# A change to a kernel

A Trainium2 kernel in raw Bass. Each change is traced through the code before it is run; then its result is given, and at the end why.

## The inputs

From the reference program:

~~~python
D_MODEL = 1024
BATCH = 1
SEQ = 512
DEPTH = 1
DEC_BATCH = 8
DEC_SEQ = 4
PAST_LEN = 1024
PAGE_SIZE = 128
NSA_HEADS = 16
NSA_GROUPS = 4
NSA_HPG = NSA_HEADS // NSA_GROUPS
NSA_DK = D_MODEL // NSA_HEADS
CMP_BLOCK = 32
CMP_STRIDE = 16
CMP_HID = 4 * NSA_DK
SEL_BLOCK = 64
N_SEL = 16
WINDOW = 512
FORCE_BONUS = 1e4
N_KV_SLOTS = 4
DIFF_HEADS = 8
DIFF_DD = D_MODEL // (2 * DIFF_HEADS)
DIFF_DV = 2 * DIFF_DD
D_FF = 4 * D_MODEL
NUM_BUCKETS = 32
MAX_DISTANCE = 128
Q_BLOCK = 128
EPS = 1e-6
NEG_INF = -1e30
TINY = 1e-30
SPLIT_SIZES = (NSA_HEADS * NSA_DK, 6 * NSA_GROUPS * NSA_DK, 3 * NSA_HEADS,
               2 * DIFF_HEADS * DIFF_DD, 2 * DIFF_HEADS * DIFF_DD, DIFF_HEADS * DIFF_DV,
               D_MODEL, D_MODEL)
SPLIT_POINTS = tuple(int(v) for v in np.cumsum(SPLIT_SIZES)[:-1])
N_IN = int(sum(SPLIT_SIZES))
kernel_name = "nsa_diffattn_gated_hybrid_step"
~~~

The reference program's inputs, by name, type and shape:

~~~text
x_prompt: float32 [1, 512, 1024]
x_sample: float32 [8, 4, 1024]
cache_nsa_kv: float32 [1, 80, 128, 4, 4, 64]
cache_diff_kv: float32 [1, 80, 128, 2, 8, 128]
cache_nsa_win: float32 [1, 8, 512, 2, 4, 64]
page_table: int32 [8, 8]
rel_bias_table: float32 [32, 24]
attn_norm: float32 [1, 1024]
w_in: float32 [1, 1024, 7728]
nsa_q_gain: float32 [1, 64]
nsa_k_gain: float32 [1, 64]
cmp_pe_k: float32 [1, 32, 64]
cmp_w1_k: float32 [1, 2048, 256]
cmp_w2_k: float32 [1, 256, 64]
cmp_pe_v: float32 [1, 32, 64]
cmp_w1_v: float32 [1, 2048, 256]
cmp_w2_v: float32 [1, 256, 64]
diff_q_gain: float32 [1, 64]
diff_k_gain: float32 [1, 64]
lambda_q1: float32 [1, 64]
lambda_k1: float32 [1, 64]
lambda_q2: float32 [1, 64]
lambda_k2: float32 [1, 64]
diff_subln: float32 [1, 128]
w_o: float32 [1, 1024, 1024]
mlp_norm: float32 [1, 1024]
w_up: float32 [1, 1024, 4096]
w_down: float32 [1, 4096, 1024]
~~~

## The kernel

This version passes the check below. Parts that the changes do not touch are left out, as marked.

~~~python
import math
from contextlib import ExitStack
import numpy as np
import concourse.bass as bass
from concourse import mybir
from concourse.alu_op_type import AluOpType as ALU
F32 = mybir.dt.float32
F32R = mybir.dt.float32r
I32 = mybir.dt.int32
ACT = mybir.ActivationFunctionType
AX = mybir.AxisListType
P = 128
D_MODEL = 1024
SEQ = 512
# ... lines 15 to 20 left out
HEADS, GROUPS, DK = 16, 4, 64
HPG = HEADS // GROUPS
KVW = GROUPS * DK
CMP_BLOCK, CMP_STRIDE, CMP_HID = 32, 16, 256
# ... lines 25 to 27 left out
DHEADS, DD, DV = 8, 64, 128
D_FF = 4 * D_MODEL
# ... lines 30 to 32 left out
TINY = 1e-30
# ... lines 34 to 36 left out
QT = SEQ // P
TT = QT + 1
CW = 512
# ... lines 40 to 43 left out
class Chain:
    def __init__(self, eng, sem, base=0):
        self.eng, self.sem, self.base, self.n = eng, sem, base, 0
    def __call__(self, ins):
        self.n += 1
        ins.then_inc(self.sem, 1)
        self.eng.wait_ge(self.sem, self.base + self.n)
class Space:
    def __init__(self, nc, ctx, stage):
        self.nc, self.ctx, self.stage, self.sems = nc, ctx, stage, []
        ctx.callback(self.clear)
    def sb(self, name, shape, dt=F32):
        return self.ctx.enter_context(self.nc.sbuf_tensor(f"{self.stage}_{name}", shape, dt))
    def ctx_sb(self, ctx, name, shape, dt=F32):
        return ctx.enter_context(self.nc.sbuf_tensor(f"{self.stage}_{name}", shape, dt))
    def ps(self, name, shape):
        return self.ctx.enter_context(self.nc.psum_tensor(f"{self.stage}_{name}", shape, F32))
    def sem(self, name):
        self.sems.append(self.nc.alloc_semaphore(f"{self.stage}_{name}"))
        return self.sems[-1]
# ... lines 64 to 66 left out
class Shared:
    def __init__(self, nc, ctx):
        s = Space(nc, ctx, "all")
        self.space = s
        self.big = s.sb("big", [P, 2, KT * CW])
        self.ident = s.sb("ident", [P, P])
        self.table = s.sb("table", [1, DEC_B * N_PAGES], I32)
        self.ident_in, self.table_in, self.small_in = s.sem("ident_in"), s.sem("table_in"), s.sem("small_in")
        self.w1_in = [s.sem(f"w1_in{k}") for k in range(2)]
        self.w1_hi, self.w1_lo, self.pages_in = s.sem("w1_hi"), s.sem("w1_lo"), s.sem("pages_in")
        self.h_in = [s.sem(f"h_in{u}") for u in range(HEADS_AT_ONCE)]
        self.consts_in, self.q_in, self.kc_in = s.sem("consts_in"), s.sem("q_in"), s.sem("kc_in")
        self.sel_in = [s.sem(f"sel_in{k}") for k in range(N_PAGES)]
        self.win_in = [s.sem(f"win_in{k}") for k in range(WINDOW // P)]
        self.dk_in = [s.sem(f"dk_in{k}") for k in range(KEY_PAGES)]
    def weights(self, ctx):
# ... lines 83 to 85 left out
        self.lo = s.ctx_sb(ctx, "lo", [P, 2, KT * CW], F32R)
        self.pe_t = s.ctx_sb(ctx, "pe_t", [P, 2, 2 * KT])
        self.w2 = s.ctx_sb(ctx, "w2", [P, 2, 2, DK])
        self.k_gain = s.ctx_sb(ctx, "k_gain", [P, DK])
# ... lines 90 to 96 stand in the diff
        self.con = s.ctx_sb(ctx, "con", [P, C_ALL])
        self.selw = s.ctx_sb(ctx, "selw", [CMPS, N_SLC])
        self.b_nsa = s.ctx_sb(ctx, "b_nsa", [P, DECW])
        self.b_win = s.ctx_sb(ctx, "b_win", [P, WINDOW + DEC_T])
# ... lines 101 to 107 stand in the diff
    sp.dma_start(a.con[:], d["decode_constants"]).then_inc(g.consts_in, 16)
    sp.dma_start(a.selw[:], d["select_weights"]).then_inc(g.consts_in, 16)
    for b in range(2):
        rows = slice(ROWS * b, ROWS * (b + 1))
# ... lines 112 to 148 left out
    return bass.AP(tensor=ap.tensor, offset=ap.offset, ap=[[0, n]] + [list(x) for x in ap.ap][-1:])
# ... lines 150 to 164 left out
    return bass.AP(tensor=t.tensor, offset=t.offset, ap=[[BROW, HEADS + DHEADS], [1, BROW]])
def bias_strips(d, first, n):
    t = d["kc_s"]
    return bass.AP(tensor=t.tensor, offset=t.offset + first * BROW + BTOP - 384, ap=[[BROW, n], [-1, P], [1, STRIP]])
def project(nc, d, shared):
    with ExitStack() as ctx:
# ... lines 171 to 176 left out
        ident = shared.ident
# ... lines 178 to 236 left out
        def _(sp):
            for t in range(QT):
                sp.dma_start(x[:, t, :], d["x_prompt"][t * P:(t + 1) * P, :]).then_inc(x_in[t], 16)
            sp.dma_start(ident[:], d["ident"]).then_inc(shared.ident_in, 16)
# ... lines 241 to 262 left out
            pages = shared.first[:].rearrange("p (j e) -> p j e", j=CMP_STRIDE)
            n_normed = 0
            for n, (c, t) in enumerate(units):
                if t == 0 and FIRST_PAGES <= c < FIRST_PAGES + 8:
# ... lines 267 to 271 left out
                    for i in PAGE_ORDER[2 * (c - FIRST_PAGES):2 * (c - FIRST_PAGES) + 2]:
                        page_load(nc, sp, shared, d, pages, 0, i).then_inc(shared.pages_in, 16)
# ... lines 274 to 295 left out
                for dst, src in dests(c, t):
                    sp.dma_start(dst, src).then_inc(stored[n % 3], 16)
# ... lines 298 to 301 left out
        def _(act):
            def square(t):
# ... lines 304 to 306 left out
                nc.scalar.activation(squares[:], x[:, t, :], ACT.Square, accum_out=ssum[:, t:t + 1]).then_inc(x_sq, 1)
            def high_parts(k):
                act.wait_ge(x_turned, k + 1)
                nc.scalar.activation(xh[:, k, :], pt[:, k % 2, :], ACT.Copy, scale=gain[:, k:k + 1]).then_inc(x_hi, 1)
# ... lines 311 to 318 left out
            for half in range(2):
                k = slice(KH * half, KH * (half + 1))
                act.wait_ge(first_in[half], 16)
                nc.scalar.activation(wh[:, 0, k, :], w[:, 0, k, :], ACT.Copy).then_inc(first_hi, 1)
            act.wait_ge(x_rstd, 1)
            nc.scalar.activation(rstd[:], ssum[:], ACT.Sqrt).then_inc(x_sq, 1)
            def split(c):
# ... lines 326 to 328 left out
                nc.scalar.activation(wh[:, c % 2, :, :], w[:, c % 2, :, :], ACT.Copy).then_inc(w_hi, 1)
# ... lines 330 to 334 left out
            nc.scalar.activation(wgh[:], wg[:], ACT.Copy).then_inc(w_hi, 1)
            act.wait_ge(x_rstd, 2)
            n_sq = 0
            for n, (c, t) in enumerate(units):
# ... lines 339 to 341 left out
                if (c, t) == (NC - 1, QT):
                    act.wait_ge(tile_done, n + 1)
                    act.wait_ge(shared.w1_in[0], 16)
                    nc.scalar.activation(shared.hi[:, 1, :], shared.big[:, 1, :], ACT.Copy).then_inc(shared.w1_hi, 1)
# ... lines 346 to 355 left out
                if kind == "gate":
# ... lines 357 to 359 left out
                    nc.scalar.activation(y[0:rws, n % 3, 0:cols], ps[0:rws, t, 0:cols],
                                         ACT.Sigmoid, scale=rstd[0:rws, t:t + 1]).then_inc(bank_free[t], 1)
# ... lines 362 to 364 left out
        def _(dve):
# ... lines 366 to 452 left out
        def _(pe):
# ... lines 454 to 521 left out
def compress(nc, d, shared):
    with ExitStack() as ctx:
# ... lines 524 to 536 left out
        ident, gain = shared.ident, shared.k_gain
# ... lines 538 to 547 left out
        turned, x_hi, x_lo = s.sem("turned"), s.sem("x_hi"), s.sem("x_lo")
        wrapped_hi, wrapped_lo, half_done = s.sem("wrapped_hi"), s.sem("wrapped_lo"), s.sem("half_done")
        hid_mm, hid_ready, hid_turned, row_mm = s.sem("hid_mm"), s.sem("hid_ready"), s.sem("hid_turned"), s.sem("row_mm")
        squared, summed, rooted, step_sem, out_ready = (
# ... lines 552 to 566 left out
        def _(sp):
# ... lines 568 to 602 left out
        def _(act):
# ... lines 604 to 617 left out
            def gelu(n):
                if n >= 2:
                    act.wait_ge(row_mm, n - 1)
                for ht in range(2):
                    act.wait_ge(hid_mm, 2 * n + ht + 1)
                    nc.scalar.activation(hid[:, n % 2, ht, :], ph[:, 2 * (n % 2) + ht, :], ACT.Gelu_apprx_tanh,
                                         bias=pe_h[:, 2 * (n % 2) + ht:2 * (n % 2) + ht + 1]).then_inc(hid_ready, 1)
# ... lines 625 to 643 left out
            for k in range(2):
                for jh in range(2):
                    i = BANKS + 2 * k + jh
                    act.wait_ge(turned, i + 1)
                    nc.scalar.activation(xph[k][:, 4 * jh:4 * jh + 4, 0:P], pt[:, i % 2, :].rearrange("p (j c) -> p j c", j=4),
                                         ACT.Copy).then_inc(x_hi, 1)
# ... lines 650 to 656 left out
        def _(dve):
            step = Chain(dve, step_sem)
# ... lines 659 to 672 left out
            def lay_out(v):
# ... lines 674 to 680 left out
                if v >= 2:
                    dve.wait_ge(turned, 4 * (v - 1) if v < HALVES + 2 else BANKS + v - HALVES - 1)
# ... lines 683 to 698 left out
            def rows(n):
# ... lines 700 to 707 left out
                nc.vector.tensor_reduce(stat[0:r, 0, :], sq[0:r, :].rearrange("p (g e) -> p g e", e=DK),
                                        AX.X, ALU.add).then_inc(summed, 1)
                dve.wait_ge(summed, n + 1)
                nc.vector.tensor_scalar(stat[0:r, 0, :], stat[0:r, 0, :], 1.0 / DK, EPS, ALU.mult, ALU.add).then_inc(summed, 1)
# ... lines 712 to 739 left out
            for k in range(2):
# ... lines 741 to 743 left out
                dve.wait_ge(turned, i + 1)
# ... lines 745 to 749 left out
        def _(pe):
# ... lines 751 to 764 left out
            def turn(v, g):
# ... lines 766 to 772 left out
                ins.then_inc(turned, 1)
            def turn_prompt(k, jh):
# ... lines 775 to 782 left out
                ins.then_inc(turned, 1)
# ... lines 784 to 856 left out
            def hidden_turned(k):
# ... lines 858 to 861 left out
                ins.then_inc(turned, 1)
# ... lines 863 to 869 left out
HEADS_AT_ONCE = 4
LAM_INIT = 0.8 - 0.6 * math.exp(-0.3 * 0)
def lambda_steps(nc, dve, act_exp_done, lam, lv, step, ready):
# ... lines 873 to 875 left out
    nc.vector.tensor_reduce(lam[:, 1:3], lv[:, 0:2, :], AX.X, ALU.add).then_inc(ready, 1)
# ... lines 877 to 879 left out
def load_head(sp, d, g, h, u):
    tok = lambda ap: ap.rearrange("(t p) c -> p t c", p=P)
    cols = lambda slot: bass.ds(h * P + slot * 1024, P)
    dq, dk, dv, dstrip = head_places(g)
    for dst, src in ((dq[:, u, :, :], tok(d["qd"][0:SEQ, cols(0)])), (dk[:, u, :, :], tok(d["diff_p"][:, cols(0)])),
                     (dv[:, u, :, :], tok(d["diff_p"][:, cols(1)])),
                     (dstrip[:, u, :], d["toep"][bass.ds(h + HEADS, 1), :, 0:SEQ].rearrange("h p x -> (h p) x"))):
        sp.dma_start(dst, src).then_inc(g.h_in[u], 16)
def head_places(g):
    parts = [x.rearrange("p (u c) -> p u c", u=HEADS_AT_ONCE) for x in
             (g.big[:, 0, 0:2048], g.big[:, 0, 2048:4096], g.big[:, 1, 0:2048], g.big[:, 1, 2048:4096])]
    dq, dk, dv = (x.rearrange("p u (t c) -> p u t c", t=QT) for x in parts[0:3])
    return dq, dk, dv, parts[3]
def prompt_attention(nc, d, shared):
    with ExitStack() as ctx:
# ... lines 895 to 902 left out
        strip = s.sb("strip", [P, 2, HPG, STRIP])
        gates = s.sb("gates", [P, 2, QT, HPG * 3])
        dq, dk, dv, dstrip = head_places(shared)
        q_t = s.sb("q_t", [P, 2, SEQ])
# ... lines 907 to 918 stand in the diff
        osq = s.sb("osq", [P, DHEADS, DV])
        ssum = s.sb("ssum", [P, QT * DHEADS])
        ident = shared.ident
        lam, gain = shared.ahead.lam, shared.ahead.gain
        lv = s.sb("lv", [P, 4, DD])
        ps_s = s.ps("ps_s", [P, 4, CW])
        ps_t = s.ps("ps_t", [P, 2, CW])
        ps_o = s.ps("ps_o", [P, 2, CW])
        consts_in, begun, begun_keys = s.sem("consts_in"), s.sem("begun"), s.sem("begun_keys")
        g_in = [s.sem(f"g_in{u}") for u in range(2)]
        h_in = shared.h_in
        keys_mm, q_copied, k_copied = s.sem("keys_mm"), s.sem("q_copied"), s.sem("k_copied")
# ... lines 931 to 936 stand in the diff
        o_sq, o_root, ob_ready, ob_out = s.sem("o_sq"), s.sem("o_root"), s.sem("ob_ready"), s.sem("ob_out")
        block = ctx.enter_context(nc.Block())
        HP = HPG // 2
        DU, DM = QT, QT
        NU, NM = HP * QT * 3, HP * QT
        N_BASE, M_BASE = DHEADS * DU, DHEADS * DM
        G_LOADS, H_LOADS = 12, 4
        class Unit:
            def __init__(self, lhs, rhs, bias, width, values, out, clamp, m, br, nbr):
                self.lhs, self.rhs, self.bias, self.width, self.values, self.out = lhs, rhs, bias, width, values, out
                self.clamp, self.m, self.br, self.nbr = clamp, m, br, nbr
        HALF = [slice(DK * x, DK * (x + 1)) for x in range(2)]
        def group_units(u, m0):
            out = []
            for hp in range(HP):
                for t in range(QT):
                    m = m0 + QT * hp + t
                    lhs = [q_t[x, hp, P * t:P * (t + 1)] for x in HALF]
# ... lines 955 to 957 left out
                    two = [strip[:, u, 2 * hp + x, :] for x in range(2)]
                    cb = [x[:, c0:c0 + CMP_STRIDE * (CHP - 1) + 1:CMP_STRIDE] for x in two]
                    sb = [x[:, first:SEQ] for x in two]
                    o = lambda br: [ps_o[:, m % 2, DK * (3 * x + br):DK * (3 * x + br + 1)] for x in range(2)]
                    out.append(Unit(lhs, [kc_t[x, :] for x in HALF], cb, CHP, [vc[:, u, :]], o(0), 1e29, m, 0, 3))
                    out.append(Unit(lhs, [ks_t[x, 0:n] for x in HALF], sb, n, [vs[:, u, k, :] for k in range(t + 1)],
                                    o(1), 3e38, m, 1, 3))
# ... lines 965 to 975 stand in the diff
            for j, name in enumerate(("lambda_q1", "lambda_k1", "lambda_q2", "lambda_k2")):
                sp.dma_start(lv[:, j, :], spread(d[name], P)).then_inc(consts_in, 16)
            sp.dma_start(gain[:], spread(d["diff_subln"], P)).then_inc(consts_in, 16)
            def tok(ap):
                return ap.rearrange("(t p) c -> p t c", p=P)
            def load_group(g, u):
# ... lines 982 to 990 left out
                for dst, src in pairs:
                    sp.dma_start(dst, src).then_inc(g_in[u], 16)
            load_group(0, 0)
            load_group(1, 1)
            for h in range(HEADS_AT_ONCE, DHEADS):
                sp.wait_ge(combined, DM * (h - HEADS_AT_ONCE + 1) + 2)
                load_head(sp, d, shared, h, h % HEADS_AT_ONCE)
            constant_loads(sp, d, shared)
            pair_rows(sp, d, shared, 0)
            pages = page_values(sp, d, shared, 0)
# ... lines 1001 to 1007 stand in the diff
                sp.dma_start(tok(d["oa"][0:SEQ, HPG * DK * g:HPG * DK * (g + 1)]), oa[:, g % 2, :, :]).then_inc(oa_out[g % 2], 16)
                if g + 2 < GROUPS:
                    load_group(g + 2, g % 2)
            for u in range(2):
                sp.wait_ge(oa_out[u], 48)
            for t in range(QT):
                sp.wait_ge(ob_ready, t + 1)
                sp.dma_start(d["ob"][P * t:P * (t + 1), :], ob[:, t, :, :].rearrange("p h e -> p (h e)")).then_inc(ob_out, 16)
            sp.wait_ge(ob_out, 16 * QT)
        @block.gpsimd
        def _(pool):
            pool.wait_ge(combined, 2 * DM + 2)
            pool.dma_start(d["win_s"][:, 0:WINDOW - DEC_T, :], d["cache_win"][:, DEC_T:WINDOW, :]).then_inc(window_kept, 16)
            pool.wait_ge(combined, M_BASE + 2)
            step = Chain(pool, pool_step)
            for t in range(QT):
# ... lines 1024 to 1028 left out
                step(nc.gpsimd.tensor_scalar(ssum[:, DHEADS * t:DHEADS * (t + 1)], osq[:, :, 0], 1.0 / DV, EPS, ALU.mult, ALU.add))
                step(nc.gpsimd.tensor_tensor(ob[:, t, :, :], ob[:, t, :, :], gain[:].unsqueeze(1).to_broadcast([P, DHEADS, DV]),
                                             ALU.mult))
            nc.gpsimd.nop().then_inc(o_sq, 1)
            pool.wait_ge(window_kept, 16)
# ... lines 1034 to 1048 stand in the diff
                for hp in range(2):
                    for t in range(QT):
                        ins = pe.transpose(ps_s[:, 2 * hp, P * t:P * (t + 1)], q[:, u, t, P * hp:P * (hp + 1)], ident[:])
                    ins.then_inc(keys_mm, 1)
                    for t in range(QT):
# ... lines 1054 to 1060 stand in the diff
                pe.wait_ge(q_copied, DHEADS + 2 * g + 2)
                pe.wait_ge(k_copied, DHEADS + 3 * g + 3)
            def scores(x, j, n):
                pe.wait_ge(scored, 2 * n + 2)
                for a in range(2):
                    ins = pe.matmul(ps_s[:, 2 * (j % 2) + a, 0:x.width], x.lhs[a], x.rhs[a], start=True, stop=True)
                ins.then_inc(scores_mm, 1)
# ... lines 1068 to 1074 stand in the diff
                    ins.then_inc(turned, 1)
            def values(x, j, n, m0):
# ... lines 1077 to 1083 stand in the diff
                                        stop=k == len(x.values) - 1)
                ins.then_inc(values_mm, 1)
            def run(units, n0, m0, setup):
                for j in range(0, len(units) + 3, 2):
                    setup(j)
                    if j < len(units):
                        for x in (j, j + 1):
                            scores(units[x], x, n0 + x)
                    for x in (j - 2, j - 1):
                        if 0 <= x < len(units):
# ... lines 1094 to 1106 stand in the diff
                    if j in (0, NU):
                        turn_group(j // NU, 2 * i + j // NU, 16 * G_LOADS * i + 16 * G_LOADS, n0 + j, n0 + (j - 2 if j else 0))
                run(GROUP_PASS, n0, M_BASE + 2 * NM * i, next_group)
        @block.scalar
        def _(act):
            act.wait_ge(lam_dot, 1)
            nc.scalar.activation(lam[:, 1:3], lam[:, 1:3], ACT.Exp).then_inc(lam_exp, 1)
            def exps(x, j, n):
                for a in range(2):
                    act.wait_ge(scored, 2 * n + a + 5)
                    nc.scalar.activation(sc[:, j % 4, a, 0:x.width], sc[:, j % 4, a, 0:x.width], ACT.Exp, scale=-1.0,
# ... lines 1118 to 1125 stand in the diff
                for j in range(len(units) + 2):
                    setup(j)
                    if j < len(units):
# ... lines 1129 to 1140 stand in the diff
                        for hp in range(2):
                            act.wait_ge(keys_mm, 10 * i + 2 * DHEADS + 5 * (j // NU) + 2 * hp + 1)
                            nc.scalar.activation(q_t[:, hp, :], ps_s[:, 2 * hp, :], ACT.Copy).then_inc(q_copied, 1)
                run(GROUP_PASS, N_BASE + 2 * NU * i, next_group)
            act.wait_ge(o_sq, 1)
            nc.scalar.activation(ssum[:], ssum[:], ACT.Sqrt).then_inc(o_root, 1)
        @block.vector
        def _(dve):
            nc.vector.nop().then_inc(scored, 4)
            nc.vector.nop().then_inc(combined, 2)
            nc.vector.nop().then_inc(turned, 8)
            nc.vector.nop().then_inc(values_mm, 2)
            for k in range(2):
                nc.vector.nop().then_inc(p_copied[k], 1)
                nc.vector.nop().then_inc(oa_out[k], 16)
            step = Chain(dve, step_sem)
            dve.wait_ge(consts_in, 80)
            lambda_steps(nc, dve, lam_exp, lam, lv, step, lam_dot)
            step(nc.vector.tensor_scalar(gain[:], gain[:], 1.0 - LAM_INIT, None, ALU.mult))
            step(nc.vector.memset(maps[:], 1.0))
            step(nc.vector.tensor_copy(maps[:, 1:2], lam[:, 0:1]))
# ... lines 1162 to 1176 stand in the diff
                dve.wait_ge(probs, 2 * n + 2)
                out = coef[:, x.m % 4, 0:width]
                chain(nc.vector.tensor_scalar(out.rearrange("p (h b) -> p h b", h=2), rsum[:, x.m % 8, :, 0:width // 2],
                                              TINY, None, ALU.max))
                chain(nc.vector.reciprocal(out, out))
                chain(nc.vector.tensor_tensor(out, out, weights, ALU.mult))
            def group_scales(x, n, chain):
                u, hp, t = x.m // NM, x.m % NM // QT, x.m % QT
# ... lines 1185 to 1204 stand in the diff
                    setup(j)
                    if j < len(units):
                        score(units[j], j, n0 + j)
                    if 2 <= j < len(units) + 2:
                        copy(units[j - 2], j - 2, n0 + (j - 2))
                    if 3 <= j < len(units) + 3 and units[j - 3].br == units[j - 3].nbr - 1:
                        scale(units[j - 3], n0 + (j - 3))
                    if j >= LAG:
# ... lines 1213 to 1227 stand in the diff
                    if j in (0, NU):
                        u = j // NU
                        for k, dst in enumerate((ks_t, kw_t)):
                            dve.wait_ge(keys_mm, 10 * i + 2 * DHEADS + 5 * u + 2 * k + 2)
                            nc.vector.tensor_copy(dst[:], ps_s[:, 2 * k + 1, :]).then_inc(k_copied, 1)
                        dve.wait_ge(keys_mm, 10 * i + 2 * DHEADS + 5 * u + 5)
                        nc.vector.tensor_copy(kc_t[:], ps_t[:, 0, 0:CHP]).then_inc(k_copied, 1)
                        dve.wait_ge(oa_out[u], 16 * i + 16)
                run(GROUP_PASS, N_BASE + 2 * NU * i, next_group, lambda x, n: group_scales(x, n, chain),
                    lambda x, n: combine_group(x, n, chain))
            done += 4 * GROUPS * NM
            step = Chain(dve, step_sem, done)
            dve.wait_ge(o_root, 1)
# ... lines 1241 to 1291 left out
def decode_attention(nc, d, shared):
    with ExitStack() as ctx:
        s = Space(nc, ctx, "de")
        sel = shared.big[:].rearrange("p b (k e) -> p b k e", k=N_PAGES)
        ahead = shared.ahead
# ... lines 1297 to 1303 stand in the diff
        sel_n, win_n = (new_rows[FEW_ROWS, x, :].rearrange("p (b e) -> p b e", b=2) for x in range(2))
        dk_n, dv_n = new_rows[KEY_ROWS, :, :], new_rows[VALUE_ROWS, :, :]
        vc = s.sb("vc", [P, KVW])
        gates = s.sb("gates", [P, 3])
# ... lines 1308 to 1322 left out
        part = s.sb("part", [P, CW])
        o_n = s.sb("o_n", [P, DK])
        o_d = s.sb("o_d", [P, DV])
        table, ident = shared.table, shared.ident
        ps_t = s.ps("ps_t", [P, 3, CW])
        ps_s = s.ps("ps_s", [P, 2, CW])
# ... lines 1329 to 1332 left out
        begun, begun_pe = s.sem("begun"), s.sem("begun_pe")
# ... lines 1334 to 1338 left out
        turned, few_mm, few_read, scores_mm, scored = (
            s.sem(n) for n in ("turned", "few_mm", "few_read", "scores_mm", "scored"))
        copied = {"act": s.sem("copied_act"), "dve": s.sem("copied_dve")}
        max_ready, probs, coef_ready = s.sem("max_ready"), s.sem("probs"), s.sem("coef_ready")
# ... lines 1343 to 1346 left out
        step_sem = s.sem("dve_step")
        block = ctx.enter_context(nc.Block())
        STEPS = decode_steps()
        N = len(STEPS)
# ... lines 1351 to 1355 left out
        for x, (kind, a, b) in enumerate((("sel", 0, 4), ("sel", 4, 8), ("win", 0, 4), ("dif", 0, 4), ("dif", 4, 8))):
# ... lines 1357 to 1366 left out
        after = lambda table, n: {g + n: i for g, i in table.items()}
# ... lines 1368 to 1384 left out
        level = [owner[:g + 1].count(owner[g]) for g in range(N)]
# ... lines 1386 to 1402 left out
        def _(sp):
# ... lines 1404 to 1420 left out
            def load_k(pages, i, k):
                n = N_PAGES * i + k - KEY_PAGES
                if n >= 0:
                    sp.wait_ge(turned, AT[n // N_PAGES, "dif", n % N_PAGES, 3] + 1)
# ... lines 1425 to 1431 stand in the diff
                    sp.wait_ge(diff_mm, i)
                new = slice(2 * DEC_T * i, 2 * DEC_T * (i + 1))
                sp.dma_start(dv_n, d["diff_s"][new, 1024:2048].rearrange("(b t) e -> t b e", b=2)).then_inc(dv_n_in, 16)
                load_v(pages, i, 0)
                load_v(pages, i, 1)
                if not last:
                    sp.wait_ge(q_turned, i + 1)
                    sp.wait_ge(turned, AT[i, "cmp", 0, 0] + 1)
# ... lines 1440 to 1459 left out
                if not last:
# ... lines 1461 to 1463 left out
                    pages = following
        @block.gpsimd
        def _(pool):
            for i in pairs:
# ... lines 1468 to 1473 left out
                for b in range(2):
                    for half in range(2):
                        row = ROWS * b + 32 * half + 16 * half
                        pool.dma_start(d["ob"][at + DEC_T * b:at + DEC_T * (b + 1), 512 * half:512 * (half + 1)]
                                       .rearrange("t (h e) -> h t e", e=DV), o_d[row:row + 16, :]).then_inc(diff_stored, 16)
# ... lines 1479 to 1481 left out
        def _(pe):
            def stand():
                pe.sem_inc(begun_pe, 1)
            def turn(g):
                i, kind, k, m = STEPS[g]
                bank = ps_t[:, g % 3, :]
                if kind in ("sel", "win"):
                    src, arrived = (sel, sel_in) if kind == "sel" else (win, win_in)
# ... lines 1490 to 1494 left out
                elif kind in ("sel_n", "win_n", "dif_n"):
                    src = {"sel_n": sel_n, "win_n": win_n, "dif_n": dk_n}[kind]
# ... lines 1497 to 1509 left out
                elif kind == "dif":
                    n = N_PAGES * i + k
                    if m == 0:
                        pe.wait_ge(dk_in[n % KEY_PAGES], 32 * (n // KEY_PAGES) + 32)
# ... lines 1514 to 1537 left out
                ins.then_inc(turned, 1)
            def multiply(g):
                i, kind, k, m = STEPS[g]
                tile = slot[:, g % 3, :]
                pe.wait_ge(copied[owner[g]], level[g])
                ins = None
                if kind in ("sel", "win", "sel_n", "win_n", "cmp", "dif", "dif_n"):
                    bank, at = score_place(i, kind, k)
# ... lines 1546 to 1557 left out
                    elif (kind, k, m) in (("sel", 0, 0), ("sel", 4, 0), ("win", 0, 0), ("dif", 0, 0), ("dif", 4, 0)):
                        before = NG * i + GROUP_OF[kind, k] - 1
                        if before > 0:
                            pe.wait_ge(scored, before)
                    for x in range(2):
                        for b in range(2):
                            lhs = qdb[:, 2 * m + x, b, :] if kind in ("dif", "dif_n") else qb[:, x, b, :]
# ... lines 1565 to 1573 left out
                    if (kind, k, m) in LAST:
                        ins.then_inc(scores_mm, 1)
# ... lines 1576 to 1647 left out
        def _(act):
            def exp(i, kind, tile, n):
                act.wait_ge(max_ready, 4 * i + n)
                nc.scalar.activation(tile, tile, ACT.Exp, scale=-1.0, bias=nm[:, kind, 3:4],
                                     accum_out=rs[:, kind:kind + 1]).then_inc(probs, 1)
            for g in range(TAIL):
                if g < N and owner[g] == "act":
                    act.wait_ge(turned, g + 1)
# ... lines 1656 to 1670 left out
        def _(dve):
            step = Chain(dve, step_sem)
            def stand():
                dve.sem_inc(begun, 1)
            def lowest(kind, piece, out, in0, in1, last=None):
                stand()
                ins = nc.vector.tensor_tensor_reduce(out=out, in0=in0, in1=in1, scale=-1.0, scalar=3e38 if kind else 1e29,
                                                     op0=ALU.add, op1=ALU.min,
                                                     accum_out=nm[:, kind, piece:piece + 1])
# ... lines 1680 to 1685 left out
            def read(i, x):
                n = NG * i + x
                dve.wait_ge(scores_mm, n + 1)
                bank = ps_s[:, n % 2, :]
# ... lines 1690 to 1824 left out
HALF = D_FF // 2
# ... lines 1826 to 1828 left out
def finish(nc, d, shared):
    with ExitStack() as ctx:
# ... lines 1831 to 1845 left out
        ident = shared.ident
# ... lines 1847 to 1850 left out
        h_in, consts_in = s.sem("h_in"), s.sem("consts_in")
# ... lines 1852 to 1854 left out
        merged, turned, t_hi, t_lo = s.sem("merged"), s.sem("turned"), s.sem("t_hi"), s.sem("t_lo")
# ... lines 1856 to 1860 left out
        step_sem, zeroed, y_zeroed, second_part = (s.sem(n) for n in ("dve_step", "zeroed", "y_zeroed", "second_part"))
# ... lines 1862 to 1865 left out
        NU = HALF // 256
# ... lines 1867 to 1878 left out
        def _(sp):
            def load(n):
                if n >= 2:
                    sp.wait_ge(w_split, n - 1)
                src, k = piece(n)
# ... lines 1884 to 1895 left out
            for t in range(TT):
                src = d["x_prompt"][P * t:P * (t + 1), :] if t < QT else d["x_sample"]
# ... lines 1898 to 1906 left out
        def _(pool):
# ... lines 1908 to 1916 left out
        def _(act):
# ... lines 1918 to 1971 left out
        def _(dve):
# ... lines 1973 to 2068 left out
        def _(pe):
            def turn(u):
# ... lines 2071 to 2075 left out
                src = places[u % 4] if u < len(units) else places[u % 2]
# ... lines 2077 to 2191 left out
    for name, shape, _ in OUTPUTS:
# ... lines 2193 to 2196 left out
~~~

## The check

Each version is built for the chip and then run in the instruction-level simulator with its race detector on. The run must end, and the outputs must be finite and agree with the reference within bounds. A version can fail by a data race, a semaphore race, a deadlock, NaN or inf, wrong values, a read of memory that it has not written, or a refusal by the build. The simulator fills memory that was never written with NaN and refuses most reads of bytes that still belong to an earlier tile.

## Change 1, to the kernel above

~~~diff
--- before.py
+++ after.py
@@ -90,7 +90,7 @@
 class Ahead:
     def __init__(self, s, ctx):
         self.win = s.ctx_sb(ctx, "win", [P, 2, WINDOW // P, 2 * KVW])
-        self.dk = [s.ctx_sb(ctx, f"dk{k}", [P, 2, DHEADS * P]) for k in range(KEY_PAGES - 1)]
+        self.dk = [s.ctx_sb(ctx, f"dk{k}", [P, 2, DHEADS * P]) for k in range(KEYS_AHEAD)]
         queries = s.ctx_sb(ctx, "queries", [2 * 32, D_MODEL])
         self.qn, self.qd = queries[0:2 * DEC_T, :], queries[32:32 + 2 * DEC_T, :]
         self.kc = s.ctx_sb(ctx, "kc", [P, KVW])
@@ -101,7 +101,7 @@
         self.b_dif = s.ctx_sb(ctx, "b_dif", [P, NCOL])
         self.lam = s.ctx_sb(ctx, "lam", [P, 4])
         self.gain = s.ctx_sb(ctx, "gain", [P, DV])
-KEY_PAGES = 4
+KEY_PAGES, KEYS_AHEAD = 4, 2
 N_CONSTS = 10
 def constant_loads(sp, d, g):
     a = g.ahead
@@ -907,12 +907,13 @@
         ks_t = s.sb("ks_t", [P, SEQ])
         kw_t = s.sb("kw_t", [P, SEQ])
         kc_t = s.sb("kc_t", [P, CHP])
-        sc = s.sb("sc", [P, 4, 2, SEQ])
+        sc = s.sb("sc", [P, 6, 2, SEQ])
         p_t = s.sb("p_t", [P, 2, 2, SEQ])
-        nmax = s.sb("nmax", [P, 4, 2])
+        nmax = s.sb("nmax", [P, 6, 2])
         rsum = s.sb("rsum", [P, 8, 2, 3])
         maps = s.sb("maps", [P, 2])
         coef = s.sb("coef", [P, 4, 6])
+        mix = s.sb("mix", [P, 8, 3])
         part = s.sb("part", [P, 2, 6 * DK])
         oa = s.sb("oa", [P, 2, QT, HPG * DK])
         ob = s.sb("ob", [P, QT, DHEADS, DV])
@@ -931,6 +932,8 @@
         scores_mm, scored, probs, turned, values_mm = (
             s.sem(n) for n in ("scores_mm", "scored", "probs", "turned", "values_mm"))
         p_copied = [s.sem(f"p_copied{k}") for k in range(2)]
+        mixed, h_turned, h_values = s.sem("mixed"), s.sem("h_turned"), s.sem("h_values")
+        h_copied = {"act": s.sem("h_copied_act"), "dve": s.sem("h_copied_dve")}
         combined, step_sem, lam_dot, lam_exp = s.sem("combined"), s.sem("dve_step"), s.sem("lam_dot"), s.sem("lam_exp")
         oa_out = [s.sem(f"oa_out{u}") for u in range(2)]
         window_kept, pool_step = s.sem("window_kept"), s.sem("pool_step")
@@ -965,11 +968,26 @@
                     out.append(Unit(lhs, [kw_t[x, 0:n] for x in HALF], sb, n, [vw[:, u, k, :] for k in range(t + 1)],
                                     o(2), 3e38, m, 2, 3))
             return out
-        def head_units(u, m0):
-            return [Unit([q_t[x, 0, P * t:P * (t + 1)] for x in HALF], [ks_t[x, 0:P * (t + 1)] for x in HALF],
-                         [dstrip[:, u, P * (QT - 1 - t):SEQ]] * 2, P * (t + 1), [dv[:, u, k, :] for k in range(t + 1)],
-                         [ps_o[:, t % 2, DV * x:DV * (x + 1)] for x in range(2)], 3e38, m0 + t, 0, 1) for t in range(QT)]
-        HEAD_PASS = [x for k in range(HEADS_AT_ONCE) for x in head_units(k, DM * k)]
+        class Head:
+            def __init__(self, n):
+                h, t = divmod(n, QT)
+                self.n, self.h, self.t, self.u, self.width = n, h, t, h % HEADS_AT_ONCE, P * (t + 1)
+                keys = (ks_t, kw_t)[h % 2]
+                self.lhs = [q_t[x, h % 2, P * t:P * (t + 1)] for x in HALF]
+                self.rhs = [keys[x, 0:self.width] for x in HALF]
+                self.bias = dstrip[:, self.u, P * (QT - 1 - t):SEQ]
+                self.values = [dv[:, self.u, k, :] for k in range(t + 1)]
+                self.p_t = p_t[:, n % 4 // 2, n % 2, :]
+                self.out = ps_o[:, n % 2, 0:DV]
+        HEADS_PASS = [Head(n) for n in range(N_BASE)]
+        TURN_ORDER = [("q", 0), ("k", 0)]
+        for j in range(0, N_BASE + 4, 2):
+            if j % QT == 2 and j // QT + 1 < DHEADS:
+                TURN_ORDER += [("q", j // QT + 1), ("k", j // QT + 1)]
+            TURN_ORDER += [("p", n) for n in (j - 4, j - 3) if 0 <= n < N_BASE]
+        TURN = {x: r for r, x in enumerate(TURN_ORDER)}
+        copier = ["dve" if kind == "k" else "act" for kind, _ in TURN_ORDER]
+        copies = [copier[:r + 1].count(copier[r]) for r in range(len(TURN_ORDER))]
         GROUP_PASS = [x for k in range(2) for x in group_units(k, NM * k)]
         @block.sync
         def _(sp):
@@ -1001,7 +1019,7 @@
             sp.wait_ge(combined, M_BASE + 2)
             sel_load(sp, d, shared, pages, range(N_PAGES))
             win_load(sp, d, shared, 0)
-            for k in range(KEY_PAGES - 1):
+            for k in range(KEYS_AHEAD):
                 key_load(sp, d, shared, pages, 0, k)
             for g in range(GROUPS):
                 sp.wait_ge(combined, M_BASE + NM * (g + 1) + 2)
@@ -1034,15 +1052,47 @@
         @block.tensor
         def _(pe):
             pe.wait_ge(consts_in, 80)
-            def turn_head(u, h, level, n):
-                pe.wait_ge(h_in[u], level)
-                pe.wait_ge(scored, 2 * n + 4)
-                for k, src in enumerate((dq, dk)):
+            def place(x):
+                r = TURN[x]
+                if r >= 2:
+                    pe.wait_ge(h_copied[copier[r - 2]], copies[r - 2])
+                return ps_t[:, r % 2, :]
+            def turn_head(h):
+                u = h % HEADS_AT_ONCE
+                pe.wait_ge(h_in[u], 16 * H_LOADS * (h // HEADS_AT_ONCE + 1))
+                pe.sem_inc(begun_keys, 1)
+                for name, src in (("q", dq), ("k", dk)):
+                    bank = place((name, h))
                     for t in range(QT):
-                        ins = pe.transpose(ps_s[:, k, P * t:P * (t + 1)], src[:, u, t, :], ident[:])
-                    ins.then_inc(keys_mm, 1)
-                pe.wait_ge(q_copied, h + 1)
-                pe.wait_ge(k_copied, h + 1)
+                        ins = pe.transpose(bank[:, P * t:P * (t + 1)], src[:, u, t, :], ident[:])
+                    ins.then_inc(h_turned, 1)
+            def head_scores(x):
+                if x.t == 0:
+                    for name in "qk":
+                        r = TURN[name, x.h]
+                        pe.wait_ge(h_copied[copier[r]], copies[r])
+                    pe.sem_inc(begun_keys, 1)
+                if x.n >= 2:
+                    pe.wait_ge(scored, 4 + 2 * (x.n - 1))
+                for a in range(2):
+                    ins = pe.matmul(ps_s[:, 2 * (x.n % 2) + a, 0:x.width], x.lhs[a], x.rhs[a], start=True, stop=True)
+                ins.then_inc(scores_mm, 1)
+            def head_turn(x):
+                pe.wait_ge(mixed, x.n + 1)
+                pe.sem_inc(begun_keys, 1)
+                bank = place(("p", x.n))
+                for k in range(x.t + 1):
+                    ins = pe.transpose(bank[:, P * k:P * (k + 1)], sc[:, x.n % 6, 0, P * k:P * (k + 1)], ident[:])
+                ins.then_inc(h_turned, 1)
+            def head_values(x):
+                r = TURN["p", x.n]
+                pe.wait_ge(h_copied[copier[r]], copies[r])
+                pe.sem_inc(begun_keys, 1)
+                if x.n >= 2:
+                    pe.wait_ge(combined, 2 + x.n - 1)
+                for k, v in enumerate(x.values):
+                    ins = pe.matmul(x.out, x.p_t[:, P * k:P * (k + 1)], v, start=k == 0, stop=k == x.t)
+                ins.then_inc(h_values, 1)
             def turn_group(u, g, level, n, n_turned):
                 pe.wait_ge(g_in[u], level)
                 pe.wait_ge(scored, 2 * n + 4)
@@ -1054,7 +1104,7 @@
                         k = (ks, kw)[hp][:, u, t, :, :].rearrange("p a e -> p (a e)")
                         ins = pe.transpose(ps_s[:, 2 * hp + 1, P * t:P * (t + 1)], k, ident[:])
                     ins.then_inc(keys_mm, 1)
-                pe.wait_ge(p_copied[0], n_turned + 1)
+                pe.wait_ge(p_copied[0], n_turned - N_BASE + 1)
                 pe.sem_inc(begun_keys, 1)
                 pe.transpose(ps_t[:, 0, 0:CHP], kc[:, u, :, :].rearrange("p a e -> p (a e)"),
                              ident[0:CHP, 0:CHP]).then_inc(keys_mm, 1)
@@ -1068,7 +1118,7 @@
             def turn(x, j, n):
                 for a in range(2):
                     pe.wait_ge(probs, 2 * n + a + 1)
-                    pe.wait_ge(p_copied[a], n + 1)
+                    pe.wait_ge(p_copied[a], n - N_BASE + 1)
                     for k, v in enumerate(x.values):
                         r = v.shape[0]
                         ins = pe.transpose(ps_t[0:r, a, P * k:P * (k + 1)], sc[:, j % 4, a, P * k:P * k + r], ident[:])
@@ -1077,7 +1127,7 @@
                 if x.br == 0:
                     pe.wait_ge(combined, m0 + x.m + 1)
                 for a in range(2):
-                    pe.wait_ge(p_copied[a], n + 2)
+                    pe.wait_ge(p_copied[a], n - N_BASE + 2)
                     for k, v in enumerate(x.values):
                         r = v.shape[0]
                         ins = pe.matmul(x.out[a], p_t[0:r, j % 2, a, P * k:P * (k + 1)], v, start=k == 0,
@@ -1094,13 +1144,18 @@
                             turn(units[x], x, n0 + x)
                         if 0 <= x - 1 < len(units):
                             values(units[x - 1], x - 1, n0 + (x - 1), m0)
-            with pe.Fori(0, DHEADS // HEADS_AT_ONCE) as i:
-                n0 = DU * HEADS_AT_ONCE * i
-                def next_head(j):
-                    k = j // DU
-                    if j % DU == 0 and k < HEADS_AT_ONCE:
-                        turn_head(k, HEADS_AT_ONCE * i + k, 16 * H_LOADS * i + 16 * H_LOADS, n0 + j)
-                run(HEAD_PASS, n0, DM * HEADS_AT_ONCE * i, next_head)
+            turn_head(0)
+            for j in range(0, N_BASE + 6, 2):
+                for n in (j, j + 1):
+                    if n < N_BASE:
+                        head_scores(HEADS_PASS[n])
+                if ("q", j // QT + 1) in TURN and j % QT == 2:
+                    turn_head(j // QT + 1)
+                for n in (j - 4, j - 3):
+                    if 0 <= n < N_BASE:
+                        head_turn(HEADS_PASS[n])
+                    if 0 <= n - 2 < N_BASE:
+                        head_values(HEADS_PASS[n - 2])
             with pe.Fori(0, GROUPS // 2) as i:
                 n0 = N_BASE + 2 * NU * i
                 def next_group(j):
@@ -1118,8 +1173,8 @@
                                          bias=nmax[:, j % 4, a:a + 1], accum_out=rsum[:, x.m % 8, a, x.br:x.br + 1]
                                          ).then_inc(probs, 1)
             def copy(x, j, n):
-                act.wait_ge(turned, 2 * n + 9)
-                act.wait_ge(values_mm, n + 1)
+                act.wait_ge(turned, 2 * (n - N_BASE) + 9)
+                act.wait_ge(values_mm, n - N_BASE + 1)
                 r, w = x.values[0].shape[0], P * len(x.values)
                 nc.scalar.activation(p_t[0:r, j % 2, 0, 0:w], ps_t[0:r, 0, 0:w], ACT.Copy).then_inc(p_copied[0], 1)
             def run(units, n0, setup):
@@ -1129,12 +1184,33 @@
                         exps(units[j], j, n0 + j)
                     if j >= 2:
                         copy(units[j - 2], j - 2, n0 + (j - 2))
-            with act.Fori(0, DHEADS // HEADS_AT_ONCE) as i:
-                def next_head(j):
-                    if j % DU == 0 and j // DU < HEADS_AT_ONCE:
-                        act.wait_ge(keys_mm, 2 * HEADS_AT_ONCE * i + 2 * (j // DU) + 1)
-                        nc.scalar.activation(q_t[:, 0, :], ps_s[:, 0, :], ACT.Copy).then_inc(q_copied, 1)
-                run(HEAD_PASS, DU * HEADS_AT_ONCE * i, next_head)
+            def head_exps(x):
+                for a in range(2):
+                    act.wait_ge(scored, 4 + 2 * x.n + a + 1)
+                    nc.scalar.activation(sc[:, x.n % 6, a, 0:x.width], sc[:, x.n % 6, a, 0:x.width], ACT.Exp, scale=-1.0,
+                                         bias=nmax[:, x.n % 6, a:a + 1], accum_out=rsum[:, x.n % 8, a, 0:1]).then_inc(probs, 1)
+            def head_queries(h):
+                r = TURN["q", h]
+                act.wait_ge(h_turned, r + 1)
+                nc.scalar.activation(q_t[:, h % 2, :], ps_t[:, r % 2, :], ACT.Copy).then_inc(h_copied["act"], 1)
+            def head_copy(x):
+                r = TURN["p", x.n]
+                act.wait_ge(h_turned, r + 1)
+                if x.n >= 4:
+                    act.wait_ge(h_values, x.n - 3)
+                nc.scalar.activation(x.p_t[:, 0:x.width], ps_t[:, r % 2, 0:x.width], ACT.Copy).then_inc(h_copied["act"], 1)
+            head_queries(0)
+            for j in range(0, N_BASE + 4, 2):
+                if j < N_BASE:
+                    head_exps(HEADS_PASS[j])
+                if j % QT == 2 and ("q", j // QT + 1) in TURN:
+                    head_queries(j // QT + 1)
+                if 0 <= j - 4 < N_BASE:
+                    head_copy(HEADS_PASS[j - 4])
+                if j < N_BASE:
+                    head_exps(HEADS_PASS[j + 1])
+                if 0 <= j - 3 < N_BASE:
+                    head_copy(HEADS_PASS[j - 3])
             with act.Fori(0, GROUPS // 2) as i:
                 def next_group(j):
                     if j in (0, NU):
@@ -1162,15 +1238,15 @@
             done = step.n
             def score(x, j, n):
                 dve.wait_ge(scores_mm, n + 1)
-                dve.wait_ge(turned, 2 * n + 2)
+                dve.wait_ge(turned, 2 * (n - N_BASE) + 2)
                 dve.sem_inc(begun, 1)
                 for a in range(2):
                     nc.vector.tensor_tensor_reduce(out=sc[:, j % 4, a, 0:x.width], in0=ps_s[:, 2 * (j % 2) + a, 0:x.width],
                                                    in1=x.bias[a], scale=-1.0, scalar=x.clamp, op0=ALU.add, op1=ALU.min,
                                                    accum_out=nmax[:, j % 4, a:a + 1]).then_inc(scored, 1)
             def copy(x, j, n):
-                dve.wait_ge(turned, 2 * n + 10)
-                dve.wait_ge(values_mm, n + 1)
+                dve.wait_ge(turned, 2 * (n - N_BASE) + 10)
+                dve.wait_ge(values_mm, n - N_BASE + 1)
                 r, w = x.values[0].shape[0], P * len(x.values)
                 nc.vector.tensor_copy(p_t[0:r, j % 2, 1, 0:w], ps_t[0:r, 1, 0:w]).then_inc(p_copied[1], 1)
             def scales(x, n, width, weights, chain):
@@ -1185,20 +1261,41 @@
                 scales(x, n, 6, gates[:, u, t, 6 * hp:6 * hp + 6], chain)
             def combine_group(x, n, chain):
                 u, hp, t = x.m // NM, x.m % NM // QT, x.m % QT
-                dve.wait_ge(values_mm, n + 3)
+                dve.wait_ge(values_mm, n - N_BASE + 3)
                 chain(nc.vector.tensor_tensor(part[:, x.m % 2, :].rearrange("p (b e) -> p b e", e=DK),
                                               ps_o[:, x.m % 2, 0:6 * DK].rearrange("p (b e) -> p b e", e=DK),
                                               coef[:, x.m % 4, :].unsqueeze(2).to_broadcast([P, 6, DK]), ALU.mult))
                 nc.vector.tensor_reduce(oa[:, u, t, P * hp:P * (hp + 1)].rearrange("p (h e) -> p h e", h=2),
                                         part[:, x.m % 2, :].rearrange("p (h b e) -> p h e b", h=2, e=DK),
                                         AX.X, ALU.add).then_inc(combined, 1)
-            def combine_head(x, n, h, chain):
-                k, t = x.m % 2, x.m % QT
-                dve.wait_ge(values_mm, n + 3)
-                chain(nc.vector.tensor_scalar(part[:, x.m % 2, 0:DV], ps_o[:, k, DV:2 * DV], coef[:, x.m % 4, 1:2], None, ALU.mult))
-                out = ob[:, t, bass.ds(h, 1), :].rearrange("p a e -> p (a e)")
-                nc.vector.scalar_tensor_tensor(out=out, in0=ps_o[:, k, 0:DV], scalar=coef[:, x.m % 4, 0:1],
-                                               in1=part[:, x.m % 2, 0:DV], op0=ALU.mult, op1=ALU.add).then_inc(combined, 1)
+            def head_score(x):
+                dve.wait_ge(scores_mm, x.n + 1)
+                if x.n >= 6:
+                    dve.wait_ge(h_turned, TURN["p", x.n - 6] + 1)
+                dve.sem_inc(begun, 1)
+                for a in range(2):
+                    nc.vector.tensor_tensor_reduce(out=sc[:, x.n % 6, a, 0:x.width], in0=ps_s[:, 2 * (x.n % 2) + a, 0:x.width],
+                                                   in1=x.bias, scale=-1.0, scalar=3e38, op0=ALU.add, op1=ALU.min,
+                                                   accum_out=nmax[:, x.n % 6, a:a + 1]).then_inc(scored, 1)
+            def head_keys(h):
+                r = TURN["k", h]
+                dve.wait_ge(h_turned, r + 1)
+                nc.vector.tensor_copy((ks_t, kw_t)[h % 2][:], ps_t[:, r % 2, :]).then_inc(h_copied["dve"], 1)
+            def head_mix(n):
+                dve.wait_ge(probs, 2 * n + 4)
+                two = slice(n % 8, n % 8 + 2)
+                step(nc.vector.tensor_scalar(mix[:, two, 0:2], rsum[:, two, :, 0], TINY, None, ALU.max))
+                step(nc.vector.reciprocal(mix[:, two, 0:2], mix[:, two, 0:2]))
+                step(nc.vector.tensor_tensor(mix[:, two, 0:2], mix[:, two, 0:2], maps[:].unsqueeze(1).to_broadcast([P, 2, 2]), ALU.mult))
+                step(nc.vector.scalar_tensor_tensor(out=mix[:, two, 2], in0=rsum[:, two, 0, 0], scalar=TINY, in1=mix[:, two, 1],
+                                                    op0=ALU.max, op1=ALU.mult))
+                for x in HEADS_PASS[n:n + 2]:
+                    both = sc[:, x.n % 6, :, 0:x.width]
+                    nc.vector.scalar_tensor_tensor(out=both[:, 0, :], in0=both[:, 1, :], scalar=mix[:, x.n % 8, 2:3],
+                                                   in1=both[:, 0, :], op0=ALU.mult, op1=ALU.add).then_inc(mixed, 1)
+            def head_combine(x):
+                dve.wait_ge(h_values, x.n + 1)
+                nc.vector.tensor_scalar(ob[:, x.t, x.h, :], x.out, mix[:, x.n % 8, 0:1], None, ALU.mult).then_inc(combined, 1)
             def run(units, n0, setup, scale, combine):
                 LAG = 4
                 for j in range(len(units) + LAG):
@@ -1213,15 +1310,20 @@
                         x = units[j - LAG]
                         if x.br == x.nbr - 1:
                             combine(x, n0 + (j - LAG))
-            with dve.Fori(0, DHEADS // HEADS_AT_ONCE) as i:
-                chain = Chain(dve, step_sem, 4 * DM * HEADS_AT_ONCE * i + done)
-                def next_head(j):
-                    if j % DU == 0 and j // DU < HEADS_AT_ONCE:
-                        dve.wait_ge(keys_mm, 2 * HEADS_AT_ONCE * i + 2 * (j // DU) + 2)
-                        nc.vector.tensor_copy(ks_t[:], ps_s[:, 1, :]).then_inc(k_copied, 1)
-                run(HEAD_PASS, DU * HEADS_AT_ONCE * i, next_head, lambda x, n: scales(x, n, 2, maps[:], chain),
-                    lambda x, n: combine_head(x, n, HEADS_AT_ONCE * i + x.m // DM, chain))
-            done += 4 * M_BASE
+            head_keys(0)
+            for j in range(0, N_BASE + 8, 2):
+                for n in (j - 8, j - 7):
+                    if 0 <= n < N_BASE:
+                        head_combine(HEADS_PASS[n])
+                if j < N_BASE:
+                    head_score(HEADS_PASS[j])
+                if 0 <= j - 2 < N_BASE:
+                    head_mix(j - 2)
+                if j < N_BASE:
+                    head_score(HEADS_PASS[j + 1])
+                if j % QT == 2 and ("k", j // QT + 1) in TURN:
+                    head_keys(j // QT + 1)
+            done = step.n
             with dve.Fori(0, GROUPS // 2) as i:
                 chain = Chain(dve, step_sem, 4 * 2 * NM * i + done)
                 def next_group(j):
@@ -1297,7 +1399,7 @@
         win, dk, qn, qd, kc = ahead.win, ahead.dk, ahead.qn, ahead.qd, ahead.kc
         con, selw, b_nsa, b_win, b_dif = ahead.con, ahead.selw, ahead.b_nsa, ahead.b_win, ahead.b_dif
         lam, gain = ahead.lam, ahead.gain
-        dk.append(s.sb("dk", [P, 2, DHEADS * P]))
+        dk += [s.sb(f"dk{k}", [P, 2, DHEADS * P]) for k in range(len(dk), KEY_PAGES)]
         dv = s.sb("dv", [P, 2, N_PAGES, DHEADS * DV])
         FEW_ROWS, KEY_ROWS, VALUE_ROWS = (slice(x, x + DEC_T) for x in (0, 32, 64))
         new_rows = s.sb("new_rows", [96, 2, DHEADS * P])
@@ -1425,7 +1527,8 @@
                 key_load(sp, d, shared, pages, i, k)
             load_new(0)
             pages = page_values(sp, d, shared, 0)
-            load_k(pages, 0, KEY_PAGES - 1)
+            for k in range(KEYS_AHEAD, KEY_PAGES):
+                load_k(pages, 0, k)
             for i in range(PAIRS):
                 last = i + 1 == PAIRS
                 if i:
~~~

### Trace

1. The hunks in order.
   - `Ahead.dk` holds `KEYS_AHEAD` = 2 pages instead of 3; `KEYS_AHEAD` is a new constant.
   - `sc` and `nmax` grow from 4 to 6 slots; `mix` [P, 8, 3] is new.
   - New semaphores: `mixed`, `h_turned`, `h_values`, and the pair `h_copied`.
   - `head_units` becomes class `Head`, with `TURN_ORDER`, `copier` and `copies`.
   - The sync engine loads 2 key pages ahead; decode loads pages 2 and 3 itself.
   - PE: `turn_head` now uses `ps_t` and `h_turned`. `head_scores`, `head_turn` and `head_values` are new. The head loop is unrolled, and `p_copied` waits lose `N_BASE`.
   - ACT: `head_exps`, `head_queries` and `head_copy` replace the head `Fori`; group waits on `turned` and `values_mm` are rebased.
   - DVE: `head_score`, `head_keys`, `head_mix` and `head_combine` replace the head `Fori`; `done = step.n`.
   - Decode: `dk +=` appends the missing pages.

2. Space. One dk page is 2 x 1024 x 4 = 8192 bytes per partition, and the prompt stage loses one. `sc` gains 2 x 2 x 512 x 4 = 8192. `nmax` gains 16 and `mix` takes 96, so the net growth is 112 bytes. In decode, 2 + 2 pages give the same 4 as before. PSUM tiles are unchanged at 4 + 2 + 2 = 8 banks.

3. Key pages in decode. `len(dk)` is 2 when the `range(len(dk), KEY_PAGES)` comprehension starts, so pages 2 and 3 are made. `load_k(pages, 0, k)` for k = 2, 3 has n = -2, -1, so it does not wait. The loads reach pages 0 to 3 once each.

4. Does `copies` match the order in which ACT copies? For j = 2, `TURN_ORDER` adds q1, k1. For j = 4 it adds p0, p1; for j = 6, q2, k2, p2, p3. At j = 6 ACT runs `head_exps(6)`, `head_queries(2)`, `head_copy(2)`, `head_exps(7)`, `head_copy(3)`, which is q2, p2, p3. PE issues `turn_head(2)`, then turns 2 and 3. All three orders agree. At j = 34 the last turns are p30 and p31, and ACT's range also ends at 34.

5. `ps_t` banks. `place` puts turn r in bank r % 2 after the copy of r - 2. k1 is r = 3 and waits for k0's DVE copy; p0 is r = 4 and waits for q1's ACT copy. No bank is written while its former copy reads it.

6. `ps_s` banks. Unit n waits for `scored` at 4 + 2(n - 1). With the initial 4, that is both reductions of n - 2, the last user of the same two banks. For n = 2 the value is 6; for n = 31 it is 64.

7. `sc`, `nmax` and `rsum` reuse. Score n ≥ 6 waits for the turn of n - 6, and that turn follows `mixed`, which follows both exps. `rsum` n % 8 is rewritten by exp n + 8, which waits for score n + 8; DVE issues that after `head_mix(n)`, whose reads of `rsum` are step-waited.

8. `mix` reuse: can `head_mix(j - 2)` overwrite slots that units j - 10 and j - 9 still need? Trip j first runs combine j - 8 and j - 7. Combine j - 7 waits for `h_values` j - 6, and PE issued that product after `combined` reached 2 + j - 8, which counts units up to j - 9. The question closes there. `p_t` has four slots, and copy n waits for `h_values` n - 3, meaning product n - 4 is done.

9. Arithmetic. `mix` 0 is 1/r0, `mix` 1 is maps1/r1, and `mix` 2 is r0 x maps1/r1. The mixed row is e0 + `mix`2 x e1; scaled by 1/r0 after the product, it gives the same combination as before. Reads of `mix` by `scalar_tensor_tensor` follow a step wait.

10. Do the heads progress? Take j = 6. PE's scores 6 and 7 need scores 4 and 5 done. `turn_head(2)` needs the copies of p0 and p1, which ACT makes at j = 4. Turns 2 and 3 need `mixed` 4, given by `head_mix(2)` at DVE j = 4; turn 3 also needs k2's copy at the end of DVE j = 6, before which DVE needs only scores 6 and 7, probs 8 (exps 2 and 3... `head_mix(4)` needs probs 12, exps 4 and 5, made at ACT j = 4), and the turns of units 0 and 1, made at PE j = 4. The head pass runs through.

11. Which waits used counts that the removed blocks supplied? Old `turn_head` ended each source with `.then_inc(keys_mm, 1)`, 2 x 8 = 16 increments. The old ACT `next_head` did `.then_inc(q_copied, 1)` 8 times, and the old DVE one did `.then_inc(k_copied, 1)` 8 times. The new code counts on `h_turned` and `h_copied` instead. `turned`, `values_mm` and `p_copied` waits were rebased with `- N_BASE`. Were `keys_mm`, `q_copied` and `k_copied` rebased as well?

12. The group lines are unchanged. PE: `pe.wait_ge(q_copied, DHEADS + 2 * g + 2)` and `pe.wait_ge(k_copied, DHEADS + 3 * g + 3)`. ACT: `act.wait_ge(keys_mm, 10 * i + 2 * DHEADS + 5 * (j // NU) + 2 * hp + 1)`. DVE: `dve.wait_ge(keys_mm, 10 * i + 2 * DHEADS + 5 * u + 2 * k + 2)`. All keep the head offset.

13. First group, i = 0, j = 0, g = 0. PE passes `scored` at 2 x 32 + 4 = 68, which is 4 + 64. It turns queries and keys for two hp, raising `keys_mm` to 4. `p_copied[0]` needs 32 - 32 + 1 = 1, supplied by the nop. The kc transpose takes `keys_mm` to 5. PE then waits for `q_copied` ≥ 10 and `k_copied` ≥ 11.

14. ACT waits for `keys_mm` ≥ 16 + 1 = 17 before its first `q_copied` increment, and DVE waits for 18 before its first `k_copied`. `keys_mm` stands at 5. The next increments come from PE's next `turn_group`, behind its own wait.

15. Could another line supply the 16? The DVE nops raise `scored`, `combined`, `turned`, `values_mm`, `p_copied` and `oa_out` only. PE's and ACT's code for this stage is printed in full between listing and diff. In the old code 16, 8 and 8 were exactly the offsets, so unseen unchanged lines added nothing. The suspicion holds: ACT and DVE wait for PE, and PE waits for ACT and DVE.

16. Weighing. The head pass shows no conflict in its slots, banks or values, and space barely moves. The stale offsets bind on every schedule, at the first group after the heads, before any output of the group pass. The forecast is a hang between PE, ACT and DVE on `keys_mm`, `q_copied` and `k_copied`.

Verdict before the run: it deadlocks (chance of passing: 3 in 100).

### Result

The version deadlocked.

~~~text
DeadlockException: Deadlock detected!
simulate(): machine quiescent with 7 timeline(s) still parked — deadlock:
  Core 0: PE waits for ACT, ACT waits for PE.
  The program has branches, so an instruction said to be still to come may never run.
  Core 0: PE is stuck at I-18228 (FusedRegOps, just before kernel.py:1116): pa_q_copied (Sem137) is 0 and must be >= 10. ACT I-7685 (Activation, kernel.py:1219) would add 1, but ACT is stuck at it; 3 more instructions would add to it.
  Core 0: ACT is stuck at I-7685 (Activation, kernel.py:1219): pa_keys_mm (Sem136) is 5 and must be >= 17. PE I-6062 (Matmult, kernel.py:1101) adds 1 on each pass of its loop, and PE is stuck in that loop at I-18228; 9 more instructions would add to it.
  Core 0: SP is stuck at I-5346 (DMACopy, kernel.py:1026): pa_combined (Sem151) is 34 and must be >= 42. DVE I-9247 (TensorReduce, kernel.py:1268) would add 1, but comes 79 instructions after I-9093, where DVE is stuck; 15 more instructions would add to it.
  Core 0: PL is stuck at I-10327 (EventSemaphore, just before kernel.py:65): barrier_Pool_Activation_PE_DVE_SP_gather (Sem96) is 0 and must be >= 4. SP I-10324 (Drain, just after kernel.py:1033) would add 1, but comes 34 instructions after I-5346, where SP is stuck; 27 more instructions would add to it.
  Core 0: DVE is stuck at I-9093 (TensorCopy, kernel.py:1334): pa_keys_mm (Sem136) is 5 and must be >= 18. PE I-6062 (Matmult, kernel.py:1101) adds 1 on each pass of its loop, and PE is stuck in that loop at I-18228; 9 more instructions would add to it.
~~~

## Trying a fix

Steps 11 to 15 found it: pa_q_copied 0 against 10, and pa_keys_mm 5 against 17 on ACT and 18 on DVE, with DHEADS = 8. All five group waits, DVE's last keys_mm wait included, must drop the offset their removed head increments supplied.

~~~diff
--- before.py
+++ after.py
@@ -1109,6 +1109,6 @@
                 pe.transpose(ps_t[:, 0, 0:CHP], kc[:, u, :, :].rearrange("p a e -> p (a e)"),
                              ident[0:CHP, 0:CHP]).then_inc(keys_mm, 1)
-                pe.wait_ge(q_copied, DHEADS + 2 * g + 2)
-                pe.wait_ge(k_copied, DHEADS + 3 * g + 3)
+                pe.wait_ge(q_copied, 2 * g + 2)
+                pe.wait_ge(k_copied, 3 * g + 3)
             def scores(x, j, n):
                 pe.wait_ge(scored, 2 * n + 2)
@@ -1216,5 +1216,5 @@
                     if j in (0, NU):
                         for hp in range(2):
-                            act.wait_ge(keys_mm, 10 * i + 2 * DHEADS + 5 * (j // NU) + 2 * hp + 1)
+                            act.wait_ge(keys_mm, 10 * i + 5 * (j // NU) + 2 * hp + 1)
                             nc.scalar.activation(q_t[:, hp, :], ps_s[:, 2 * hp, :], ACT.Copy).then_inc(q_copied, 1)
                 run(GROUP_PASS, N_BASE + 2 * NU * i, next_group)
@@ -1331,7 +1331,7 @@
                         u = j // NU
                         for k, dst in enumerate((ks_t, kw_t)):
-                            dve.wait_ge(keys_mm, 10 * i + 2 * DHEADS + 5 * u + 2 * k + 2)
+                            dve.wait_ge(keys_mm, 10 * i + 5 * u + 2 * k + 2)
                             nc.vector.tensor_copy(dst[:], ps_s[:, 2 * k + 1, :]).then_inc(k_copied, 1)
-                        dve.wait_ge(keys_mm, 10 * i + 2 * DHEADS + 5 * u + 5)
+                        dve.wait_ge(keys_mm, 10 * i + 5 * u + 5)
                         nc.vector.tensor_copy(kc_t[:], ps_t[:, 0, 0:CHP]).then_inc(k_copied, 1)
                         dve.wait_ge(oa_out[u], 16 * i + 16)
~~~

Each group raises keys_mm by 5, q_copied by 2 and k_copied by 3, which the waits now count from zero. ACT passes at 1 and 3, DVE at 2, 4 and 5, and PE at 2 and 3. Space is unchanged. The handover looks ordered: DVE reaches the groups after h_values 32, and PE has waited for every p_t copy. The remaining risk is a fault in the group or decode stages that the hang hid. Chance of passing: 88 in 100.

The patched version passed the check.

The run confirms that the five thresholds without the head offsets let the group pass and the later stages finish; it does not show any one of the five edits to be needed alone. The patch cures the fault: each wait now counts only what the groups supply. It gives up no overlap and no part of the change.

## Why change 1 failed

The rule comes from the code: a wait cannot pass a count that nobody can supply. Before the change, the head loops' own increments made up the offsets exactly, which protected these lines. A chip would hang too; the Trainium skill's page on debugging hangs lists unsatisfiable semaphore waits as a cause. No chip run is shown.

The trace in hindsight. The forecast was right, and steps 12 to 14 decided it. The `k_copied` wait for 11 was never reached.

One slip, in step 10: "DVE needs only scores 6 and 7, probs 8". DVE's trip j = 6 runs `head_mix(4)`, which waits for 2 x 4 + 4 = 12; 8 belongs to `head_mix(2)` at j = 4. The same sentence goes on to give 12, and the conclusion stands: `pa_combined` at 34 shows all 32 head units combined.

The patched version leaves the head pass, banks, slots and space of steps 2 to 10 unchanged and passed, so the simulator found nothing there.

To carry over. When a change moves a phase's increments onto new semaphores, list every wait that remains on the old ones, and subtract from each threshold the removed increments that it counted, or supply that count elsewhere.
